# A change to a kernel

A Trainium2 kernel in Tile for eight cores. Each change is traced through the code before it is run; then its result is given, and at the end why.

## The inputs

From the reference program:

~~~python
D_MODEL = 1024
BATCH = 1
SEQ = 512
DEPTH = 1
N_META = 16
BLOCK_Q = 128
RMS_EPS = 1e-6
MLA_HEADS = 16
MLA_Q_RANK = 256
MLA_KV_RANK = 128
MLA_NOPE_DIM = 64
MLA_ROPE_DIM = 32
MLA_V_DIM = 64
MLA_WIDTH = MLA_HEADS * MLA_V_DIM
MLA_SCALE = 1.0 / math.sqrt(MLA_NOPE_DIM + MLA_ROPE_DIM)
ROPE_THETA = 10000.0
FOX_HEADS = 16
FOX_HEAD_DIM = 64
FOX_WIDTH = FOX_HEADS * FOX_HEAD_DIM
FOX_SCALE = 1.0 / math.sqrt(FOX_HEAD_DIM)
IN_SPLITS = (MLA_Q_RANK, MLA_KV_RANK, MLA_ROPE_DIM, MLA_WIDTH,
             FOX_WIDTH, FOX_WIDTH, FOX_WIDTH, FOX_HEADS, FOX_WIDTH,
             D_MODEL, D_MODEL)
IN_WIDTH = sum(IN_SPLITS)
kernel_name = 'hybrid_mla_fox_gated_merge'
_drawn_inputs = setup_float32
def setup_float32(seed: int = 0) -> dict:
    key = jax.random.key(0)
    ks = jax.random.split(key, 13)
    f32 = jnp.float32
    def gain(k, n):
        return 1.0 + 0.1 * jax.random.normal(k, (DEPTH, n), f32)
    def dense(k, fan_in, fan_out):
        return jax.random.normal(k, (DEPTH, fan_in, fan_out), f32) * fan_in ** -0.5
    return {
        'x': jax.random.normal(ks[0], (BATCH, SEQ, D_MODEL), f32),
        'meta_tokens': jax.random.normal(ks[1], (N_META, D_MODEL), f32),
        'pre_norm_g': gain(ks[2], D_MODEL),
        'w_in': dense(ks[3], D_MODEL, IN_WIDTH),
        'fox_forget_b': jax.random.uniform(ks[4], (DEPTH, FOX_HEADS), f32, 1.0, 4.0),
        'mla_q_norm_g': gain(ks[5], MLA_Q_RANK),
        'mla_kv_norm_g': gain(ks[6], MLA_KV_RANK),
        'w_uq': dense(ks[7], MLA_Q_RANK, MLA_HEADS * (MLA_NOPE_DIM + MLA_ROPE_DIM)),
        'w_ukv': dense(ks[8], MLA_KV_RANK, MLA_HEADS * (MLA_NOPE_DIM + MLA_V_DIM)),
        'w_br_mla': dense(ks[9], MLA_WIDTH, D_MODEL),
        'w_br_fox': dense(ks[10], FOX_WIDTH, D_MODEL),
        'w_out': dense(ks[11], D_MODEL, D_MODEL),
        'post_norm_g': gain(ks[12], D_MODEL),
    }
def setup_float32(seed=0):
    import zlib
    import numpy as np
    out = dict(_drawn_inputs(seed))
    spreads = {}
    factors = {}
    for name, (base, spread) in spreads.items():
        noise = np.random.default_rng([zlib.crc32(name.encode()), seed]).standard_normal(out[name].shape)
        drawn = base * np.exp(spread * noise) if base else spread * noise
        out[name] = __import__('jax').numpy.asarray(drawn.astype(out[name].dtype))
    for name, factor in factors.items():
        out[name] = (out[name] * factor).astype(out[name].dtype)
    return out
def setup_inputs():
    return {k: jnp.asarray(v).astype(jnp.bfloat16) for k, v in setup_float32(0).items()}
~~~

## The kernel

This version passes the check below. Parts that the changes do not touch are left out, as marked.

~~~python
import math
import ml_dtypes
import numpy as np
from concourse import bass, bass_isa, mybir
BF = mybir.dt.bfloat16
F32 = mybir.dt.float32
ACT = mybir.ActivationFunctionType
ALU = mybir.AluOpType
AX = mybir.AxisListType
D = 1024
NM = 16
S = 512
L = S + NM
EPS = 1e-6
MLA_SCALE = 1.0 / math.sqrt(96.0)
FOX_SCALE = 0.125
O_LAT, O_ZM, O_FQ, O_FK, O_FV, O_F, O_ZF, O_G = 0, 416, 1440, 2464, 3488, 4512, 4528, 5552
G8 = [list(range(8))]
SHARD = ("core_a", "core_b", "hbm")
def input_shard_spec():
    return {
        "w_uq": (None, None, SHARD),
        "w_ukv": (None, None, SHARD),
        "fox_forget_b": (None, SHARD),
    }
ONES2 = float(np.array([1.0, 1.0], ml_dtypes.bfloat16).view(np.float32)[0])
def _rope_tables():
    half = 16
    inv = 10000.0 ** (-np.arange(half, dtype=np.float64) / half)
    ang = np.arange(L, dtype=np.float64)[:, None] * inv[None, :]
    c, s = np.cos(ang), np.sin(ang)
    ktab = np.concatenate([c, c, -s, s], axis=1).astype(np.float32)
    cq = np.concatenate([c.T, c.T], 0)[:, NM:]
    sq = np.concatenate([-s.T, s.T], 0)[:, NM:]
    qtab = np.concatenate([cq, sq, cq, sq], 0).astype(ml_dtypes.bfloat16)
    return ktab, qtab
def kernel(tc, ins, outs):
    nc = tc.nc
    PE, DVE, SC, GP, SP = nc.tensor, nc.vector, nc.scalar, nc.gpsimd, nc.sync
# ... lines 40 to 43 left out
    qtab_d = nc.inline_tensor(qtab_np, name="qtab_c")
    with tc.block(schedule_with_timeline_sim=True):
# ... lines 46 to 49 left out
        ):
            def T(shape, dt, name):
                return sb.tile(shape, dt, name=name)
            def pbf(name, tag):
                return ps.tile([128, 1024], BF, name=name, tag=tag, bufs=2)
            def pf(name, tag):
                return ps.tile([128, 512], F32, name=name, tag=tag, bufs=2)
            def behind(ins, other):
                tc.add_manual_dep(ins.ins, other.ins.name,
                                  mybir.DependencyInfo(mybir.DependencyClass.NoSync, mybir.DependencyReason.DATA),
                                  reason="issue order")
            def after(ins, other):
                tc.add_manual_dep(ins.ins, other.ins.name,
                                  mybir.DependencyInfo(mybir.DependencyClass.Sync, mybir.DependencyReason.DATA),
                                  reason="load pacing")
            gl = T([11, 128], BF, "gl")
            SC.dma_start(out=gl[0:8, :], in_=ins["pre_norm_g"][0, :].rearrange("(k p) -> k p", p=128))
            SC.dma_start(out=gl[8:10, :], in_=ins["mla_q_norm_g"][0, :].rearrange("(k p) -> k p", p=128))
            SC.dma_start(out=gl[10:11, :], in_=ins["mla_kv_norm_g"][:, :])
            xb = [T([128, D], BF, f"xb{b}") for b in range(4)]
            xo = T([80, D], BF, "xo")
            for b in range(4):
                SP.dma_start(out=xb[b][:], in_=x[0, 128 * b:128 * (b + 1), :])
            SP.dma_start(out=xo[64:80, :], in_=meta[:, :])
            pid = SP.partition_id()
            SP.dma_start(out=xo[0:64, :], in_=x[0, bass.ds(pid * 64, 64), :])
            w_v = w_in[0].rearrange("(k p) n -> p k n", p=128)
            def wload(name, off, n):
                t = T([128, 8, n], BF, name)
                return t, SP.dma_start(out=t[:], in_=w_v[:, :, bass.ds(pid * n + off, n)])
            wfv = T([128, 8, 130], BF, "wfv")
            SP.dma_start(out=wfv[:, :, 0:128], in_=w_v[:, :, bass.ds(pid * 128 + O_FV, 128)])
            SP.dma_start(out=wfv[:, :, 128:130], in_=w_v[:, :, bass.ds(pid * 2 + O_F, 2)])
            fb = T([128, 2], BF, "fb")
            SP.dma_start(out=fb[:], in_=ins["fox_forget_b"][0:1, :].broadcast_to([128, 2]))
            wfk, _ = wload("wfk", O_FK, 128)
            wlat = T([128, 8, 416], BF, "wlat")
            for h in range(2):
                SP.dma_start(out=wlat[:, 4 * h:4 * h + 4, :], in_=w_v[:, 4 * h:4 * h + 4, 0:416])
            ktab = T([80, 64], F32, "ktab")
            SP.dma_start(out=ktab[64:80, :], in_=ktab_d[0:NM, :])
            SP.dma_start(out=ktab[0:64, :], in_=ktab_d[bass.ds(pid * 64 + NM, 64), :])
            wfq, _ = wload("wfq", O_FQ, 128)
            wz = T([128, 8, 256], BF, "wz")
            SP.dma_start(out=wz[:, :, 128:256], in_=w_v[:, :, bass.ds(pid * 128 + O_ZF, 128)])
            SP.dma_start(out=wz[:, :, 0:128], in_=w_v[:, :, bass.ds(pid * 128 + O_ZM, 128)])
            wuq_r = T([128, 2, 192], BF, "wuq_r")
            SP.dma_start(out=wuq_r[:], in_=ins["w_uq"][0].rearrange("(k p) n -> p k n", p=128))
            wukv = T([128, 2, 128], BF, "wukv")
            for w in range(2):
                SP.dma_start(out=wukv[:, w, :].rearrange("p (h c) -> p h c", h=2),
                             in_=ins["w_ukv"][0].rearrange("p (h w c) -> p h w c", h=2, w=2)[:, :, w, :])
            qtab = T([128, S], BF, "qtab")
            SP.dma_start(out=qtab[:], in_=qtab_d[:, :])
            wg, _ = wload("wg", O_G, 256)
            held = []
            wbr = {}
            for nm in ("w_br_fox", "w_br_mla", "w_out"):
                wbr[nm] = T([128, 8, D], BF, nm)
                v = ins[nm][0].rearrange("(k p) n -> p k n", p=128)
                for h in range(4):
                    held.append(SP.dma_start(out=wbr[nm][:, 2 * h:2 * h + 2, :], in_=v[:, 2 * h:2 * h + 2, :]))
            wout = wbr["w_out"]
            gbc = T([128, 256], BF, "gbc")
            xr = T([128, 2, 256], BF, "xr")
            for j in range(4):
                held.append(SP.dma_start(out=gbc[32 * j:32 * j + 32, :],
                            in_=ins["post_norm_g"][0:1, 256 * j:256 * j + 256].broadcast_to([32, 256])))
                held.append(SP.dma_start(out=xr[32 * j:32 * j + 32, :, :],
                                         in_=x[0, bass.ds(pid * 64, 64), 256 * j:256 * j + 256]
                                         .rearrange("(c t) f -> t c f", c=2)))
            for i in range(3, len(held)):
                after(held[i], held[i - 3])
            SC.preload_act_table_set("natural_log_exp_and_others")
            ident = T([128, 128], BF, "ident")
            DVE.memset(ident[:], 1.0)
            GP.affine_select(out=ident[:], in_=ident[:], pattern=[[1, 128]], compare_op=ALU.is_equal, fill=0.0,
                             base=0, channel_multiplier=-1)
            W = T([128, 384], F32, "W")
            DVE.memset(W[:], 1.0)
            GP.affine_select(out=W[:], in_=W[:], pattern=[[1, 384]], compare_op=ALU.is_equal, fill=0.0,
                             base=-128, channel_multiplier=-1)
            identf = W[:, 128:256]
            warm = T([128, 512], BF, "warm")
            DVE.memset(warm[:].bitcast(F32), ONES2)
            wp = pf("warm", "o")
            for _ in range(7):
                PE.matmul(wp[:], lhsT=warm[:, 0:128], rhs=warm[:], start=True, stop=True)
            tri = T([128, L], BF, "tri")
            DVE.memset(tri[:].bitcast(F32), ONES2)
# ... lines 140 to 146 left out
            KF = [T([128, L], BF, f"KF{h}") for h in range(2)]
            QF = [T([128, S], BF, f"QF{h}") for h in range(2)]
            KM = [T([128, L], BF, f"KM{h}") for h in range(2)]
            QM = [T([128, S], BF, f"QM{h}") for h in range(2)]
            VF = T([128, 5, 2, 65], BF, "VF")
            VM = T([128, 5, 2, 65], BF, "VM")
            LF = T([128, 5, 65], BF, "LF")
            PT = {(br, h): T([128, 6 * S], BF, f"P{br}{h}") for br in "fm" for h in range(2)}
            P = {k: t[:, 0:5 * S].rearrange("p (k c) -> p k c", k=5) for k, t in PT.items()}
# ... lines 156 to 167 left out
            sqd = T([128, D], BF, "sqd")
            def square(b, src, n, eng, dst):
                if eng == "A":
                    return SC.activation(out=sqa[0:n, :], in_=src[0:n, :], func=ACT.Square, accum_out=dst)
                return DVE.scalar_tensor_tensor(out=sqd[0:n, :], in0=src[0:n, :], scalar=1.0, in1=src[0:n, :],
                                                op0=ALU.mult, op1=ALU.mult, accum_out=dst)
# ... lines 174 to 178 left out
            gcp = DVE.tensor_copy(out=gT[:], in_=gp[:, 0:11])
            def power(name, src, n, c):
                t = T([128, c], F32, name + "l")
                SC.activation(out=t[0:n, :], in_=src, func=ACT.Ln)
                r = T([128, c], F32, name)
                last = SC.activation(out=r[0:n, :], in_=t[0:n, :], func=ACT.Exp, scale=-0.5)
                return r, last
# ... lines 186 to 220 left out
            lcol = T([128, 4], F32, "lcol")
            SC.activation(out=lcol[:], in_=mcol[:], func=ACT.Ln)
            SC.activation(out=r6[:, 1:5], in_=lcol[:], func=ACT.Exp, scale=-0.5)
            rcol = r6[:, 1:5]
            mown = T([80, 1], F32, "mown")
            DVE.tensor_scalar(out=mown[:], in0=sso[:], scalar1=1.0 / D, scalar2=EPS, op0=ALU.mult, op1=ALU.add)
            rown, _ = power("rown", mown[:], 80, 1)
            mo = T([80, 2], F32, "mo")
            meps = T([80, 1], F32, "meps")
            DVE.tensor_scalar(out=meps[:], in0=mown[:], scalar1=EPS, scalar2=None, op0=ALU.mult)
            R = T([128, L], F32, "R")
            rps0 = pf("rps0", "s")
            rps1 = pf("rps1", "s")
            PE.matmul(rps1[:, 0:NM], lhsT=rown[0:80, 0:1].to_broadcast([80, 128]), rhs=W[0:80, 192:208], start=True,
                      stop=True)
            PE.matmul(rps1[:, 64:69], lhsT=W[:, 112:240], rhs=r6[:, 1:6], start=True, stop=False)
            PE.matmul(rps1[:, 64:69], lhsT=W[:, 240:368], rhs=r6[:, 0:5], start=False, stop=False)
            PE.matmul(rps1[:, 64:65], lhsT=W[0:80, 192:320], rhs=rown[0:80, 0:1], start=False, stop=True)
            rp = T([128, 5], F32, "rp")
            DVE.tensor_copy(out=rp[:], in_=rps1[:, 64:69])
            DVE.tensor_copy(out=R[:, 0:NM], in_=rps1[:, 0:NM])
            rhalf = T([128, 4], F32, "rhalf")
            DVE.tensor_scalar(out=rhalf[:], in0=rcol[:], scalar1=0.5, scalar2=None, op0=ALU.mult)
            fl = T([128, 5, 2], F32, "fl")
            DVE.memset(fl[:, 4, :], 0.0)
            for g in range(2):
                vps = pf(f"vps{g}", "mm")
                kts = (1, 2, 3) if g == 0 else (4, 0)
                for j, kt in enumerate(kts):
                    n = 128 if kt < 4 else 16
                    for k in range(8):
                        PE.matmul(vps[0:n, 130 * j:130 * j + 130], lhsT=uT[:, k, 128 * kt:128 * kt + n], rhs=wfv[:, k, :],
                                  start=k == 0, stop=k == 7)
                for j, kt in enumerate(kts):
                    n = 128 if kt < 4 else 16
                    vv = vps[0:n, 130 * j:130 * j + 128].rearrange("p (h c) -> p h c", h=2)
                    DVE.scalar_tensor_tensor(out=fl[0:n, kt, :], in0=vps[0:n, 130 * j + 128:130 * j + 130],
                                             scalar=rp[0:n, kt:kt + 1], in1=fb[0:n, :], op0=ALU.mult, op1=ALU.add)
                    SC.activation(out=VF[0:n, kt, :, 0:64], in_=vv, func=ACT.Copy, scale=rp[0:n, kt:kt + 1])
            for b in range(4):
                PE.matmul(rps0[:, 128 * b:128 * b + 128], lhsT=r6[:, b + 1:b + 2].to_broadcast([128, 128]), rhs=identf,
                          start=True, stop=True)
            flf = fl[:].rearrange("p a b -> p (a b)")
            ab = T([128, 10], F32, "ab")
            SC.activation(out=ab[:], in_=flf, func=ACT.Abs)
            SC.activation(out=ab[:], in_=ab[:], func=ACT.Exp, scale=-1.0)
            lfa = SC.activation(out=ab[:], in_=ab[:], func=ACT.Ln, bias=1.0)
            lf = T([128, 10], F32, "lf")
            DVE.scalar_tensor_tensor(out=lf[:], in0=flf, scalar=0.0, in1=ab[:], op0=ALU.min, op1=ALU.subtract)
            lfv = lf[:].rearrange("p (a b) -> p a b", b=2)
            lh = T([128, 5, 4], BF, "lh")
            DVE.tensor_copy(out=lh[:, :, 0:2], in_=lfv)
            lfl = DVE.tensor_tensor(out=lh[:, :, 2:4], in0=lfv, in1=lh[:, :, 0:2], op=ALU.subtract)
            DVE.tensor_copy(out=LF[:, :, 64:65], in_=lfv[:, :, 0:1])
            DVE.tensor_copy(out=LF[:, :, 0:1], in_=lfv[:, :, 1:2])
            behind(SC.copy(out=R[:, NM:L], in_=rps0[:]), lfa)
            kps = pf("kps", "w")
            kpm = pf("kpm", "o")
            for k in range(8):
                PE.matmul(kps[:], lhsT=wfk[:, k, :], rhs=uT[:, k, NM:L], start=k == 0, stop=k == 7)
            for k in range(8):
                PE.matmul(kpm[:, 0:NM], lhsT=wfk[:, k, :], rhs=uT[:, k, 0:NM], start=k == 0, stop=k == 7)
            for h in range(2):
                a, b = own0[h]
                ke = DVE.tensor_tensor(out=KF[h][a:b, NM:L], in0=kps[a:b, :], in1=R[a:b, NM:L], op=ALU.mult)
                behind(ke, lfl)
                ke = DVE.tensor_tensor(out=KF[h][a:b, 0:NM], in0=kpm[a:b, 0:NM], in1=R[a:b, 0:NM], op=ALU.mult)
                behind(ke, lfl)
            lat = pf("lat", "o")
            for k in range(8):
                PE.matmul(lat[0:80, 0:416], lhsT=uo[:, k, :], rhs=wlat[:, k, :], start=k == 0, stop=k == 7)
            ln = T([80, 512], BF, "ln")
            kt1 = T([80, 32], F32, "kt1")
            kt2 = T([80, 32], F32, "kt2")
            DVE.scalar_tensor_tensor(out=kt1[:], in0=lat[0:80, 384:416], scalar=rown[0:80, :], in1=ktab[:, 0:32], op0=ALU.mult,
                                     op1=ALU.mult)
            DVE.scalar_tensor_tensor(out=kt2[:, 0:16], in0=lat[0:80, 400:416], scalar=rown[0:80, :], in1=ktab[:, 32:48], op0=ALU.mult,
                                     op1=ALU.mult)
            DVE.scalar_tensor_tensor(out=kt2[:, 16:32], in0=lat[0:80, 384:400], scalar=rown[0:80, :], in1=ktab[:, 48:64], op0=ALU.mult,
                                     op1=ALU.mult)
            DVE.tensor_tensor(out=ln[:, 384:512].rearrange("p (r c) -> p r c", r=4),
                              in0=kt1[:].unsqueeze(1).to_broadcast([80, 4, 32]),
                              in1=kt2[:].unsqueeze(1).to_broadcast([80, 4, 32]), op=ALU.add)
            lsq = wk.tile([128, 256], BF, name="lsq", tag="lsq", bufs=1)
            sq_ = T([80, 2], F32, "lss")
            SC.activation(out=lsq[0:80, :], in_=lat[0:80, 0:256], func=ACT.Square, accum_out=sq_[:, 0:1])
            SC.activation(out=lsq[0:80, 0:128], in_=lat[0:80, 256:384], func=ACT.Square, accum_out=sq_[:, 1:2])
            for j, n in ((0, 256), (1, 128)):
                DVE.scalar_tensor_tensor(out=mo[:, j:j + 1], in0=sq_[:, j:j + 1], scalar=1.0 / n, in1=meps[:],
                                         op0=ALU.mult, op1=ALU.add)
            ro, lro = power("ro", mo[:], 80, 2)
            DVE.tensor_scalar(out=ln[:, 0:256], in0=lat[0:80, 0:256], scalar1=ro[0:80, 0:1], scalar2=None, op0=ALU.mult)
            DVE.tensor_scalar(out=ln[:, 256:384], in0=lat[0:80, 256:384], scalar1=ro[0:80, 1:2], scalar2=None, op0=ALU.mult)
            cps = pf("cps", "o")
            ones = tri[:, 400:528]
            for kt in range(5):
                n = 128 if kt < 4 else 16
                for t in range(kt + 1):
                    m = 128 if t < 4 else 16
                    mk = tri[0:m, 0:n] if t == kt else ones[0:m, 0:n]
                    PE.matmul(cps[0:n, 4 * kt:4 * kt + 4], lhsT=mk, rhs=lh[0:m, t, :], start=t == 0, stop=t == kt)
            ncum = T([128, 5, 2], F32, "ncum")
# ... lines 323 to 329 left out
            for kt in range(5):
                n = 128 if kt < 4 else 16
                qs = max(0, 128 * kt - NM)
                toff = NM if kt == 0 else 0
                PE.matmul(rps[0:65, qs:S], lhsT=LF[0:n, kt, :], rhs=tri[0:n, toff:toff + S - qs], start=kt == 0,
                          stop=kt == 4)
            qps = pf("qps", "w")
            for k in range(8):
                PE.matmul(qps[:], lhsT=wfq[:, k, :], rhs=uT[:, k, NM:L], start=k == 0, stop=k == 7)
            tpl = pbf("tpl", "o")
            for c in range(4):
                PE.transpose(tpl[:, 80 * c:80 * c + 80], ln[:, 128 * c:128 * c + 128], ident[0:80, 0:80])
            lat_tx = T([128, 4, 64], BF, "lat_tx")
            lat_m = T([128, 4, NM], BF, "lat_m")
            tv = tpl[:, 0:320].rearrange("p (c t) -> p c t", c=4)
            DVE.tensor_tensor(out=lat_tx[:, 0:3, :], in0=tv[:, 0:3, 0:64],
                              in1=gT[:, 8:11].unsqueeze(2).to_broadcast([128, 3, 64]), op=ALU.mult)
            lt = DVE.tensor_copy(out=lat_tx[:, 3, :], in_=tv[:, 3, 0:64])
            for d in held[2:5]:
                after(d, lt)
            DVE.tensor_tensor(out=lat_m[:, 0:3, :], in0=tv[:, 0:3, 64:80],
                              in1=gT[:, 8:11].unsqueeze(2).to_broadcast([128, 3, NM]), op=ALU.mult)
            DVE.tensor_copy(out=lat_m[:, 3, :], in_=tv[:, 3, 64:80])
            lat_rx = T([128, 8, 256], BF, "lat_rx")
            with tc.collective(replica_groups=G8, shared_outs=[lat_rx[:]], sems=1, stream="lat") as cc:
                (rs_,) = cc.sems
                inc = cc.remote_dma_broadcast_einops(lat_rx[:], lat_tx[:].rearrange("p c t -> p (c t)"), remote_sem=rs_,
                                                     repeat="R p f -> S p R f")
                cc.wait_inc(rs_, inc, acquire=[lat_rx[:]])
            lrx = lat_rx[:].rearrange("p r (c t) -> p r c t", c=4)
            for h in range(2):
                a, b = own0[h]
                DVE.tensor_tensor(out=QF[h][a:b, :], in0=qps[a:b, :], in1=R[a:b, NM:L], op=ALU.mult)
            SC.activation(out=QF[0][64:65, :], in_=rps[64:65, :], func=ACT.Copy, scale=1.0 / FOX_SCALE)
            qrow = SC.activation(out=QF[1][0:1, :], in_=rps[0:1, :], func=ACT.Copy, scale=1.0 / FOX_SCALE)
            pre = SC.preload_act_table_set("exp_and_others")
            behind(pre, qrow)
            behind(pre, lro)
            szt = T([128, 4, 256], F32, "szt")
            sums = T([128, 4, 4], F32, "sums")
            og = {br: T([128, 4, 128], BF, "og" + br) for br in "fm"}
            otx = T([128, 2, S], BF, "otx")
            orx = T([128, 16, 64], BF, "orx")
            def scores(br, h, Q, K, scale):
                p = P[(br, h)]
                GP.memset(PT[(br, h)][:, S:S + 4 * 640].rearrange("p (k c) -> p k c", c=640)[:, :, 0:112], 0.0)
                for kt in range(5):
                    n = 128 if kt < 4 else 16
                    qs = max(0, 128 * kt - NM)
                    sp = pf(f"s{br}{h}{kt}", "s")
                    last_s[0] = PE.matmul(sp[0:n, 0:S - qs], lhsT=K[:, 128 * kt:128 * kt + n], rhs=Q[:, qs:S], start=True,
                                          stop=True)
                    bias = ncum[0:n, kt, h:h + 1] if br == "f" else 0.0
                    SC.activation(out=p[0:n, kt, qs:S], in_=sp[0:n, 0:S - qs], func=ACT.Exp, scale=scale, bias=bias)
                    w = 112 if kt == 0 else n
                    GP.affine_select(out=p[0:n, kt, qs:qs + w], in_=p[0:n, kt, qs:qs + w], pattern=[[1, w]],
                                     compare_op=ALU.is_ge, fill=0.0, base=NM if kt == 0 else 0, channel_multiplier=-1)
            vcount = []
            last_s = [None]
            def values(br, h, V, zoff, idx, tag="o"):
                p = P[(br, h)]
                op = pf(f"o{br}{h}{len(vcount)}", tag)
                vcount.append(0)
                for qb in range(4):
                    for kt in range(qb + 2):
                        n = 128 if kt < 4 else 16
                        PE.matmul(op[:, 65 * qb:65 * qb + 65], lhsT=p[0:n, kt, 128 * qb:128 * qb + 128],
                                  rhs=V[0:n, kt, h, :], start=kt == 0, stop=kt == qb + 1)
                ov = op[:, 0:260].rearrange("p (q c) -> p q c", c=65)
                rs = wk.tile([128, 4], F32, name=f"rs{br}{h}{len(vcount)}", tag="rs", bufs=2)
                DVE.reciprocal(out=rs[:], in_=ov[:, :, 64])
                SC.copy(out=sums[:, idx, :], in_=ov[:, :, 64])
                for qb in range(4):
                    DVE.scalar_tensor_tensor(out=og[br][:, qb, 64 * h:64 * h + 64], in0=ov[:, qb, 0:64],
                                             scalar=rs[:, qb:qb + 1], in1=szt[:, qb, zoff + 64 * h:zoff + 64 * h + 64],
                                             op0=ALU.mult, op1=ALU.mult)
            onesc = T([128, 1], F32, "onesc")
            DVE.memset(onesc[:], 1.0)
            lot = [None]
            ltp = [None]
            flag = T([1, 1], mybir.dt.int32, "flag")
            SF = T([128, S], F32, "SF")
            SM = T([128, S], F32, "SM")
            ST = T([128, 5, S], F32, "ST")
            def turn(tag, brs):
                for i, br in enumerate(brs):
                    tp = pbf("tpg" + br + tag, tag)
                    for qb in range(4):
                        ltp[0] = PE.transpose(tp[:, 128 * qb:128 * qb + 128], og[br][:, qb, :], ident[:])
                    lot[0] = DVE.tensor_copy(out=otx[:, "fm".index(br), :], in_=tp[:, 0:512])
            def guard():
                sv = sums[:].rearrange("p a b -> p (a b)")
                cl = T([128, 16], F32, "cl")
                ok = T([128, 16], F32, "ok")
                cnt = T([128, 1], F32, "cnt")
                DVE.tensor_scalar(out=cl[:], in0=sv, scalar1=1e-20, scalar2=1e30, op0=ALU.max, op1=ALU.min)
                DVE.scalar_tensor_tensor(out=ok[:], in0=cl[:], scalar=1.0, in1=sv, op0=ALU.mult, op1=ALU.is_equal,
                                         accum_out=cnt[:])
                fp = pf("flg", "mm")
                PE.matmul(fp[0:1, 0:1], lhsT=cnt[:], rhs=onesc[:], start=True, stop=True)
                DVE.tensor_copy(out=flag[:], in_=fp[0:1, 0:1])
                turn("mm", "m")
            def again(last_gate):
                fv = nc.values_load(flag[0:1, 0:1], min_val=0, max_val=2048,
                                    engines=[mybir.EngineType.PE, mybir.EngineType.DVE, mybir.EngineType.Activation,
                                             mybir.EngineType.Pool])
                with tc.If(fv != 2048):
                    for br, h in (("f", 0), ("f", 1), ("m", 0), ("m", 1)):
                        Q, K, V, scale, zoff, i0 = ((QF, KF, VF, FOX_SCALE, 128, 0) if br == "f" else
                                                    (QM, KM, VM, MLA_SCALE, 0, 2))
                        for kt in range(5):
                            n = 128 if kt < 4 else 16
                            qs = max(0, 128 * kt - NM)
                            sp = pf(f"t{br}{h}{kt}", "s")
                            behind(PE.matmul(sp[0:n, 0:S - qs], lhsT=K[h][:, 128 * kt:128 * kt + n], rhs=Q[h][:, qs:S],
# ... lines 445 to 450 left out
                            else:
                                DVE.tensor_scalar(out=ST[0:n, kt, qs:S], in0=sp[0:n, 0:S - qs], scalar1=scale, scalar2=None,
                                                  op0=ALU.mult)
                            w = 112 if kt == 0 else n
                            GP.affine_select(out=ST[0:n, kt, qs:qs + w], in_=ST[0:n, kt, qs:qs + w], pattern=[[1, w]],
                                             compare_op=ALU.is_ge, fill=-1e30, base=NM if kt == 0 else 0,
                                             channel_multiplier=-1)
                        DVE.tensor_tensor(out=SM[:], in0=ST[:, 0, :], in1=ST[:, 1, :], op=ALU.max)
                        for kt in (2, 3, 4):
                            DVE.tensor_tensor(out=SM[:], in0=SM[:], in1=ST[:, kt, :], op=ALU.max)
                        GP.partition_all_reduce(SF[:], SM[:], 128, bass_isa.ReduceOp.max)
                        for kt in range(5):
                            n = 128 if kt < 4 else 16
                            qs = max(0, 128 * kt - NM)
                            DVE.tensor_tensor(out=ST[0:n, kt, qs:S], in0=ST[0:n, kt, qs:S], in1=SF[0:n, qs:S],
                                              op=ALU.subtract)
                            SC.activation(out=P[(br, h)][0:n, kt, qs:S], in_=ST[0:n, kt, qs:S], func=ACT.Exp)
                        values(br, h, V, zoff, i0 + h, "s")
                    turn("s", "fm")
            def ship():
                with tc.collective(replica_groups=G8, shared_outs=[orx[:]], sems=1, stream="o") as cc:
                    (rs_,) = cc.sems
                    inc = cc.remote_dma_broadcast_einops(orx[:].rearrange("p (r b) t -> p r b t", r=8),
                                                         otx[:].rearrange("p b (s t) -> p b s t", s=8),
                                                         remote_sem=rs_, rearrange="R p b S t -> S p R b t")
                    cc.wait_inc(rs_, inc, acquire=[orx[:]])
            scores("f", 0, QF[0], KF[0], FOX_SCALE)
            scores("f", 1, QF[1], KF[1], FOX_SCALE)
            wuq = T([128, 2, 2, 128], BF, "wuq")
            for dst, src, h in (((0, 64), 0, 0), ((64, 96), 64, 0), ((96, 112), 80, 0), ((112, 128), 64, 0),
                                ((0, 32), 160, 1), ((32, 48), 176, 1), ((48, 64), 160, 1), ((64, 128), 96, 1)):
                n = dst[1] - dst[0]
                GP.tensor_copy(out=wuq[:, :, h, dst[0]:dst[1]], in_=wuq_r[:, :, src:src + n])
            ckv = T([128, L], BF, "ckv")
            GP.tensor_copy(out=ckv[:, 0:NM], in_=lat_m[:, 2, :])
            DVE.tensor_copy(out=ckv[:, NM:L].rearrange("p (r t) -> p r t", r=8), in_=lrx[:, :, 2, :])
            for h in range(2):
                a, b = aug[h]
                GP.tensor_copy(out=KM[h][a:b, 0:NM], in_=lat_m[a:b, 3, :])
                GP.tensor_copy(out=KM[h][a:b, NM:L].rearrange("p (r t) -> p r t", r=8), in_=lrx[a:b, :, 3, :])
            for h in range(2):
                qp = pf(f"qp{h}", "mm")
                for c in range(2):
                    PE.matmul(qp[:], lhsT=wuq[:, c, h, :], rhs=lrx[:, :, c, :], start=c == 0, stop=c == 1)
                a, b = own0[h]
                SC.copy(out=QM[h][a:b, :], in_=qp[a:b, :])
                a, b = aug[h]
                DVE.tensor_tensor(out=QM[h][a:b, :], in0=qp[a:b, :], in1=qtab[a:b, :], op=ALU.mult)
            knp = pf("knp", "o")
            wk_n = wukv[:, 0, :]
            PE.matmul(knp[:], lhsT=wk_n, rhs=ckv[:, NM:L], start=True, stop=True)
            knm = pf("knm", "mm")
            PE.matmul(knm[:, 0:NM], lhsT=wk_n, rhs=ckv[:, 0:NM], start=True, stop=True)
            for h in range(2):
                a, b = own0[h]
                if h == 0:
                    SC.copy(out=KM[h][a:b, NM:L], in_=knp[a:b, :])
                else:
                    DVE.tensor_copy(out=KM[h][a:b, NM:L], in_=knp[a:b, :])
                DVE.tensor_copy(out=KM[h][a:b, 0:NM], in_=knm[a:b, 0:NM])
            vmp = pf("vmp", "mm")
            vmt = pf("vmt", "mm")
            for kt in range(5):
                n = 128 if kt < 4 else 16
                dst = vmp[:, 128 * kt:128 * kt + 128] if kt < 4 else vmt[0:n, 0:128]
                PE.matmul(dst, lhsT=ckv[:, 128 * kt:128 * kt + n], rhs=wukv[:, 1, :], start=True, stop=True)
            DVE.tensor_copy(out=VM[:, 0:4, :, 0:64], in_=vmp[:].rearrange("p (k h c) -> p k h c", k=4, h=2))
            DVE.tensor_copy(out=VM[0:16, 4, :, 0:64], in_=vmt[0:16, 0:128].rearrange("p (h c) -> p h c", h=2))
            scores("m", 0, QM[0], KM[0], MLA_SCALE)
            scores("m", 1, QM[1], KM[1], MLA_SCALE)
            for g in range(2):
                zp = pf(f"zp{g}", "w")
                for j in range(2):
                    qb = 2 * g + j
                    for k in range(8):
                        PE.matmul(zp[:, 256 * j:256 * j + 256], lhsT=uT[:, k, NM + 128 * qb:NM + 128 * qb + 128],
                                  rhs=wz[:, k, :], start=k == 0, stop=k == 7)
                th = wk.tile([128, 512], F32, name=f"th{g}", tag="th", bufs=2)
# ... lines 529 to 550 left out
            for j in range(2):
                th = wk.tile([128, 512], F32, name=f"tg{j}", tag="th", bufs=2)
# ... lines 553 to 562 left out
            behind(pre, last_tanh)
            def ybranch(br, w, hf):
                yp = pf(f"y{br}{hf}", "s" if br == "f" else "o")
                for c in range(4):
                    ct = 4 * hf + c
                    for k in range(8):
                        PE.matmul(yp[:, 64 * c:64 * c + 64], lhsT=w[:, k, 128 * ct:128 * ct + 128],
                                  rhs=orx[:, 2 * k + "fm".index(br), :], start=k == 0, stop=k == 7)
                return yp[:, 0:256].rearrange("p (c t) -> p c t", c=4)
# ... lines 572 to 619 left out
~~~

## The check

Each version is built for the chip and then run in the instruction-level simulator with its race detector on. The run must end, and the outputs must be finite and agree with the reference within bounds. A version can fail by a data race, a semaphore race, a deadlock, NaN or inf, wrong values, a read of memory that it has not written, or a refusal by the build. The simulator fills memory that was never written with NaN and refuses most reads of bytes that still belong to an earlier tile. Tile gives a tile its slot at its first write; tiles of one tag take their slots in the order in which the code first writes them, while other ready work may be reordered; a deadlock over slots is found when the kernel is built.

## Change 1, to the kernel above

~~~diff
--- before.py
+++ after.py
@@ -70,6 +70,14 @@
             xo = T([80, D], BF, "xo")
             for b in range(4):
                 SP.dma_start(out=xb[b][:], in_=x[0, 128 * b:128 * (b + 1), :])
+            wuq_r = T([128, 2, 192], BF, "wuq_r")
+            SP.dma_start(out=wuq_r[:], in_=ins["w_uq"][0].rearrange("(k p) n -> p k n", p=128))
+            wukv = T([128, 2, 128], BF, "wukv")
+            for w in range(2):
+                SP.dma_start(out=wukv[:, w, :].rearrange("p (h c) -> p h c", h=2),
+                             in_=ins["w_ukv"][0].rearrange("p (h w c) -> p h w c", h=2, w=2)[:, :, w, :])
+            qtab = T([128, S], BF, "qtab")
+            SP.dma_start(out=qtab[:], in_=qtab_d[:, :])
             SP.dma_start(out=xo[64:80, :], in_=meta[:, :])
             pid = SP.partition_id()
             SP.dma_start(out=xo[0:64, :], in_=x[0, bass.ds(pid * 64, 64), :])
@@ -93,22 +101,14 @@
             wz = T([128, 8, 256], BF, "wz")
             SP.dma_start(out=wz[:, :, 128:256], in_=w_v[:, :, bass.ds(pid * 128 + O_ZF, 128)])
             SP.dma_start(out=wz[:, :, 0:128], in_=w_v[:, :, bass.ds(pid * 128 + O_ZM, 128)])
-            wuq_r = T([128, 2, 192], BF, "wuq_r")
-            SP.dma_start(out=wuq_r[:], in_=ins["w_uq"][0].rearrange("(k p) n -> p k n", p=128))
-            wukv = T([128, 2, 128], BF, "wukv")
-            for w in range(2):
-                SP.dma_start(out=wukv[:, w, :].rearrange("p (h c) -> p h c", h=2),
-                             in_=ins["w_ukv"][0].rearrange("p (h w c) -> p h w c", h=2, w=2)[:, :, w, :])
-            qtab = T([128, S], BF, "qtab")
-            SP.dma_start(out=qtab[:], in_=qtab_d[:, :])
             wg, _ = wload("wg", O_G, 256)
             held = []
             wbr = {}
             for nm in ("w_br_fox", "w_br_mla", "w_out"):
                 wbr[nm] = T([128, 8, D], BF, nm)
                 v = ins[nm][0].rearrange("(k p) n -> p k n", p=128)
-                for h in range(4):
-                    held.append(SP.dma_start(out=wbr[nm][:, 2 * h:2 * h + 2, :], in_=v[:, 2 * h:2 * h + 2, :]))
+                for h in range(8):
+                    held.append(SP.dma_start(out=wbr[nm][:, h, :], in_=v[:, h, :]))
             wout = wbr["w_out"]
             gbc = T([128, 256], BF, "gbc")
             xr = T([128, 2, 256], BF, "xr")
@@ -118,8 +118,8 @@
                 held.append(SP.dma_start(out=xr[32 * j:32 * j + 32, :, :],
                                          in_=x[0, bass.ds(pid * 64, 64), 256 * j:256 * j + 256]
                                          .rearrange("(c t) f -> t c f", c=2)))
-            for i in range(3, len(held)):
-                after(held[i], held[i - 3])
+            for i in range(5, len(held)):
+                after(held[i], held[i - 5])
             SC.preload_act_table_set("natural_log_exp_and_others")
             ident = T([128, 128], BF, "ident")
             DVE.memset(ident[:], 1.0)
@@ -235,7 +235,7 @@
                       stop=True)
             PE.matmul(rps1[:, 64:69], lhsT=W[:, 112:240], rhs=r6[:, 1:6], start=True, stop=False)
             PE.matmul(rps1[:, 64:69], lhsT=W[:, 240:368], rhs=r6[:, 0:5], start=False, stop=False)
-            PE.matmul(rps1[:, 64:65], lhsT=W[0:80, 192:320], rhs=rown[0:80, 0:1], start=False, stop=True)
+            rlast = PE.matmul(rps1[:, 64:65], lhsT=W[0:80, 192:320], rhs=rown[0:80, 0:1], start=False, stop=True)
             rp = T([128, 5], F32, "rp")
             DVE.tensor_copy(out=rp[:], in_=rps1[:, 64:69])
             DVE.tensor_copy(out=R[:, 0:NM], in_=rps1[:, 0:NM])
@@ -243,6 +243,7 @@
             DVE.tensor_scalar(out=rhalf[:], in0=rcol[:], scalar1=0.5, scalar2=None, op0=ALU.mult)
             fl = T([128, 5, 2], F32, "fl")
             DVE.memset(fl[:, 4, :], 0.0)
+            late = []
             for g in range(2):
                 vps = pf(f"vps{g}", "mm")
                 kts = (1, 2, 3) if g == 0 else (4, 0)
@@ -256,10 +257,9 @@
                     vv = vps[0:n, 130 * j:130 * j + 128].rearrange("p (h c) -> p h c", h=2)
                     DVE.scalar_tensor_tensor(out=fl[0:n, kt, :], in0=vps[0:n, 130 * j + 128:130 * j + 130],
                                              scalar=rp[0:n, kt:kt + 1], in1=fb[0:n, :], op0=ALU.mult, op1=ALU.add)
-                    SC.activation(out=VF[0:n, kt, :, 0:64], in_=vv, func=ACT.Copy, scale=rp[0:n, kt:kt + 1])
-            for b in range(4):
-                PE.matmul(rps0[:, 128 * b:128 * b + 128], lhsT=r6[:, b + 1:b + 2].to_broadcast([128, 128]), rhs=identf,
-                          start=True, stop=True)
+                    vf = SC.activation(out=VF[0:n, kt, :, 0:64], in_=vv, func=ACT.Copy, scale=rp[0:n, kt:kt + 1])
+                    if g == 1:
+                        late.append(vf)
             flf = fl[:].rearrange("p a b -> p (a b)")
             ab = T([128, 10], F32, "ab")
             SC.activation(out=ab[:], in_=flf, func=ACT.Abs)
@@ -273,13 +273,19 @@
             lfl = DVE.tensor_tensor(out=lh[:, :, 2:4], in0=lfv, in1=lh[:, :, 0:2], op=ALU.subtract)
             DVE.tensor_copy(out=LF[:, :, 64:65], in_=lfv[:, :, 0:1])
             DVE.tensor_copy(out=LF[:, :, 0:1], in_=lfv[:, :, 1:2])
-            behind(SC.copy(out=R[:, NM:L], in_=rps0[:]), lfa)
             kps = pf("kps", "w")
             kpm = pf("kpm", "o")
             for k in range(8):
-                PE.matmul(kps[:], lhsT=wfk[:, k, :], rhs=uT[:, k, NM:L], start=k == 0, stop=k == 7)
+                km = PE.matmul(kps[:], lhsT=wfk[:, k, :], rhs=uT[:, k, NM:L], start=k == 0, stop=k == 7)
+                behind(km, rlast)
             for k in range(8):
                 PE.matmul(kpm[:, 0:NM], lhsT=wfk[:, k, :], rhs=uT[:, k, 0:NM], start=k == 0, stop=k == 7)
+            for b in range(4):
+                PE.matmul(rps0[:, 128 * b:128 * b + 128], lhsT=r6[:, b + 1:b + 2].to_broadcast([128, 128]), rhs=identf,
+                          start=True, stop=True)
+            behind(SC.copy(out=R[:, NM:L], in_=rps0[:]), lfa)
+            for vf in late:
+                behind(vf, lfa)
             for h in range(2):
                 a, b = own0[h]
                 ke = DVE.tensor_tensor(out=KF[h][a:b, NM:L], in0=kps[a:b, :], in1=R[a:b, NM:L], op=ALU.mult)
@@ -290,6 +296,14 @@
             for k in range(8):
                 PE.matmul(lat[0:80, 0:416], lhsT=uo[:, k, :], rhs=wlat[:, k, :], start=k == 0, stop=k == 7)
             ln = T([80, 512], BF, "ln")
+            lsq = wk.tile([128, 256], BF, name="lsq", tag="lsq", bufs=1)
+            sq_ = T([80, 2], F32, "lss")
+            SC.activation(out=lsq[0:80, :], in_=lat[0:80, 0:256], func=ACT.Square, accum_out=sq_[:, 0:1])
+            SC.activation(out=lsq[0:80, 0:128], in_=lat[0:80, 256:384], func=ACT.Square, accum_out=sq_[:, 1:2])
+            for j, n in ((0, 256), (1, 128)):
+                DVE.scalar_tensor_tensor(out=mo[:, j:j + 1], in0=sq_[:, j:j + 1], scalar=1.0 / n, in1=meps[:],
+                                         op0=ALU.mult, op1=ALU.add)
+            ro, lro = power("ro", mo[:], 80, 2)
             kt1 = T([80, 32], F32, "kt1")
             kt2 = T([80, 32], F32, "kt2")
             DVE.scalar_tensor_tensor(out=kt1[:], in0=lat[0:80, 384:416], scalar=rown[0:80, :], in1=ktab[:, 0:32], op0=ALU.mult,
@@ -301,14 +315,6 @@
             DVE.tensor_tensor(out=ln[:, 384:512].rearrange("p (r c) -> p r c", r=4),
                               in0=kt1[:].unsqueeze(1).to_broadcast([80, 4, 32]),
                               in1=kt2[:].unsqueeze(1).to_broadcast([80, 4, 32]), op=ALU.add)
-            lsq = wk.tile([128, 256], BF, name="lsq", tag="lsq", bufs=1)
-            sq_ = T([80, 2], F32, "lss")
-            SC.activation(out=lsq[0:80, :], in_=lat[0:80, 0:256], func=ACT.Square, accum_out=sq_[:, 0:1])
-            SC.activation(out=lsq[0:80, 0:128], in_=lat[0:80, 256:384], func=ACT.Square, accum_out=sq_[:, 1:2])
-            for j, n in ((0, 256), (1, 128)):
-                DVE.scalar_tensor_tensor(out=mo[:, j:j + 1], in0=sq_[:, j:j + 1], scalar=1.0 / n, in1=meps[:],
-                                         op0=ALU.mult, op1=ALU.add)
-            ro, lro = power("ro", mo[:], 80, 2)
             DVE.tensor_scalar(out=ln[:, 0:256], in0=lat[0:80, 0:256], scalar1=ro[0:80, 0:1], scalar2=None, op0=ALU.mult)
             DVE.tensor_scalar(out=ln[:, 256:384], in0=lat[0:80, 256:384], scalar1=ro[0:80, 1:2], scalar2=None, op0=ALU.mult)
             cps = pf("cps", "o")
@@ -344,9 +350,7 @@
             tv = tpl[:, 0:320].rearrange("p (c t) -> p c t", c=4)
             DVE.tensor_tensor(out=lat_tx[:, 0:3, :], in0=tv[:, 0:3, 0:64],
                               in1=gT[:, 8:11].unsqueeze(2).to_broadcast([128, 3, 64]), op=ALU.mult)
-            lt = DVE.tensor_copy(out=lat_tx[:, 3, :], in_=tv[:, 3, 0:64])
-            for d in held[2:5]:
-                after(d, lt)
+            DVE.tensor_copy(out=lat_tx[:, 3, :], in_=tv[:, 3, 0:64])
             DVE.tensor_tensor(out=lat_m[:, 0:3, :], in0=tv[:, 0:3, 64:80],
                               in1=gT[:, 8:11].unsqueeze(2).to_broadcast([128, 3, NM]), op=ALU.mult)
             DVE.tensor_copy(out=lat_m[:, 3, :], in_=tv[:, 3, 64:80])
@@ -366,7 +370,7 @@
             behind(pre, qrow)
             behind(pre, lro)
             szt = T([128, 4, 256], F32, "szt")
-            sums = T([128, 4, 4], F32, "sums")
+            rsum = T([128, 4, 4], F32, "rsum")
             og = {br: T([128, 4, 128], BF, "og" + br) for br in "fm"}
             otx = T([128, 2, S], BF, "otx")
             orx = T([128, 16, 64], BF, "orx")
@@ -396,12 +400,10 @@
                         PE.matmul(op[:, 65 * qb:65 * qb + 65], lhsT=p[0:n, kt, 128 * qb:128 * qb + 128],
                                   rhs=V[0:n, kt, h, :], start=kt == 0, stop=kt == qb + 1)
                 ov = op[:, 0:260].rearrange("p (q c) -> p q c", c=65)
-                rs = wk.tile([128, 4], F32, name=f"rs{br}{h}{len(vcount)}", tag="rs", bufs=2)
-                DVE.reciprocal(out=rs[:], in_=ov[:, :, 64])
-                SC.copy(out=sums[:, idx, :], in_=ov[:, :, 64])
+                DVE.reciprocal(out=rsum[:, idx, :], in_=ov[:, :, 64])
                 for qb in range(4):
                     DVE.scalar_tensor_tensor(out=og[br][:, qb, 64 * h:64 * h + 64], in0=ov[:, qb, 0:64],
-                                             scalar=rs[:, qb:qb + 1], in1=szt[:, qb, zoff + 64 * h:zoff + 64 * h + 64],
+                                             scalar=rsum[:, idx, qb:qb + 1], in1=szt[:, qb, zoff + 64 * h:zoff + 64 * h + 64],
                                              op0=ALU.mult, op1=ALU.mult)
             onesc = T([128, 1], F32, "onesc")
             DVE.memset(onesc[:], 1.0)
@@ -418,11 +420,11 @@
                         ltp[0] = PE.transpose(tp[:, 128 * qb:128 * qb + 128], og[br][:, qb, :], ident[:])
                     lot[0] = DVE.tensor_copy(out=otx[:, "fm".index(br), :], in_=tp[:, 0:512])
             def guard():
-                sv = sums[:].rearrange("p a b -> p (a b)")
+                sv = rsum[:].rearrange("p a b -> p (a b)")
                 cl = T([128, 16], F32, "cl")
                 ok = T([128, 16], F32, "ok")
                 cnt = T([128, 1], F32, "cnt")
-                DVE.tensor_scalar(out=cl[:], in0=sv, scalar1=1e-20, scalar2=1e30, op0=ALU.max, op1=ALU.min)
+                DVE.tensor_scalar(out=cl[:], in0=sv, scalar1=1e-30, scalar2=1e20, op0=ALU.max, op1=ALU.min)
                 DVE.scalar_tensor_tensor(out=ok[:], in0=cl[:], scalar=1.0, in1=sv, op0=ALU.mult, op1=ALU.is_equal,
                                          accum_out=cnt[:])
                 fp = pf("flg", "mm")
@@ -468,6 +470,7 @@
                         values(br, h, V, zoff, i0 + h, "s")
                     turn("s", "fm")
             def ship():
+                after(held[20], lot[0])
                 with tc.collective(replica_groups=G8, shared_outs=[orx[:]], sems=1, stream="o") as cc:
                     (rs_,) = cc.sems
                     inc = cc.remote_dma_broadcast_einops(orx[:].rearrange("p (r b) t -> p r b t", r=8),
@@ -488,7 +491,7 @@
                 a, b = aug[h]
                 GP.tensor_copy(out=KM[h][a:b, 0:NM], in_=lat_m[a:b, 3, :])
                 GP.tensor_copy(out=KM[h][a:b, NM:L].rearrange("p (r t) -> p r t", r=8), in_=lrx[a:b, :, 3, :])
-            for h in range(2):
+            def qup(h):
                 qp = pf(f"qp{h}", "mm")
                 for c in range(2):
                     PE.matmul(qp[:], lhsT=wuq[:, c, h, :], rhs=lrx[:, :, c, :], start=c == 0, stop=c == 1)
@@ -496,6 +499,7 @@
                 SC.copy(out=QM[h][a:b, :], in_=qp[a:b, :])
                 a, b = aug[h]
                 DVE.tensor_tensor(out=QM[h][a:b, :], in0=qp[a:b, :], in1=qtab[a:b, :], op=ALU.mult)
+            qup(0)
             knp = pf("knp", "o")
             wk_n = wukv[:, 0, :]
             PE.matmul(knp[:], lhsT=wk_n, rhs=ckv[:, NM:L], start=True, stop=True)
@@ -503,11 +507,12 @@
             PE.matmul(knm[:, 0:NM], lhsT=wk_n, rhs=ckv[:, 0:NM], start=True, stop=True)
             for h in range(2):
                 a, b = own0[h]
-                if h == 0:
+                if h == 1:
                     SC.copy(out=KM[h][a:b, NM:L], in_=knp[a:b, :])
                 else:
                     DVE.tensor_copy(out=KM[h][a:b, NM:L], in_=knp[a:b, :])
                 DVE.tensor_copy(out=KM[h][a:b, 0:NM], in_=knm[a:b, 0:NM])
+            qup(1)
             vmp = pf("vmp", "mm")
             vmt = pf("vmt", "mm")
             for kt in range(5):
~~~

### Trace

1. The diff, in order.
 - `wuq_r`, `wukv` and `qtab` loads move ahead of `meta`.
 - Each of three weights loads in eight `[128, 1024]` pieces instead of four; the pacing distance becomes 5.
 - `rlast` names the last `rps1` matmul (tag "s").
 - `late` collects the `g == 1` `VF` copies, which read `vps1` (tag "mm").
 - The `rps0` matmuls and the copy into `R` move after `kps` ("w") and `kpm` ("o"). `km` goes behind `rlast`; each `late` copy goes behind `lfa`.
 - The `lsq`, `sq_`, `mo` and `ro` lines move ahead of `kt1`.
 - The three `after(d, lt)` edges go.
 - `sums` and `rs` become `rsum`, with swapped guard limits.
 - `ship` adds `after(held[20], lot[0])`.
 - `qup(0)` and `qup(1)` surround the `knp`/`knm` work, and the engines of the `knp` copies swap.

2. Moved loads. None of the three uses `pid`; each tile is made by `T(...)` directly before its DMA, and the readers (`GP.tensor_copy` into `wuq`, the `wukv` matmuls, the `qtab` multiply) stay later under the same names. Closed.

3. Weight pieces. `h` runs 0..7 and `wbr[nm][:, h, :]` covers 1024 columns each time, so trips 0, 3 and 7 fill k = 0, 3 and 7, and all eight k are written. `held` has 3 × 8 = 24 weight entries plus 4 × 2 = 8, 32 in all. The pacing gives 5 after 0, 17 after 12, 31 after 26: always backwards, no cycle. `held[20]` is piece 4 of `w_out`, in range.

4. Can `rps0` moving later disturb the tag "s" slots? First writes in code order were `rps1`, then `rps0`, and remain so; two slots hold both. The copy of `rps0` into `R[:, NM:L]` is still traced before the `ke` multiply that reads `R[a:b, NM:L]`. `km` behind `rlast` is PE after PE, and `rlast` needs only `W`, `rown` and earlier matmuls. These moves form no loop.

5. The `late` edges. For `g = 1`, `kts = (4, 0)`, and the second loop traces four readers of one bank, `vps1`:
 - DVE reads `vps[0:16, 128:130]` into `fl[0:16, 4, :]`;
 - `vf` for kt 4 on ScalarE reads `vps[0:16, 0:128]`;
 - DVE reads `vps[0:128, 258:260]` into `fl[:, 0, :]`;
 - `vf` for kt 0 on ScalarE reads `vps[0:128, 130:258]`.
 Both `vf` go into `late`, then `for vf in late: behind(vf, lfa)` makes each wait in issue order for `lfa`. That edge points from an instruction traced early to one traced later. The passing code's `after(d, lt)` has such an edge too, so its direction alone is no refusal.

6. What does `lfa` need? It is the Ln of `ab`; `ab` comes from the Exp, which comes from `SC.activation(out=ab[:], in_=flf, func=ACT.Abs)`. `flf` is all ten columns of `fl`, including `fl[:, 0, :]`, written by the third instruction in step 5. So `lfa` needs the DVE read for kt 0.

7. Does that DVE read need `vf` for kt 4? The columns are disjoint and both only read, so no data edge joins them. However, 260 fp32 columns are 1040 bytes of a 2 KiB bank, and partitions 0 to 15 lie in quadrant 0 of both. The Trainium skill's page "PSUM — Partial Sum Buffer" states that ScalarE and VectorE accesses to one bank and quadrant at once raise a collision, read with read included and disjoint columns included. Tile serialises any same-bank pair of two engines within a tensor, following the traced accesses. Hence DVE kt 0 is put after `vf` kt 4, traced just before it.

8. The loop closes: `vf` kt 4 waits for `lfa`; `lfa` waits through Ln, Exp and Abs for `fl[:, 0, :]`; its writer waits for `vf` kt 4 to leave bank `vps1`. For `vf` kt 0 there is no such loop: no `fl` writer in that bank follows it. For `g = 0`, kt 1, 2, 3 are not in `late`. One trip out of five is enough for a cycle. Had the ordering edge not existed for two reads, the schedule could issue DVE kt 0 first and nothing else would block; the finding rests on read pairs being serialised.

9. `lat` reads. ScalarE squares `lat` in columns 0:256 and 256:384, then DVE reads 384:416. The serial order is now ScalarE first, and neither square needs `kt1` or `kt2`. `meps` is written earlier by DVE, and `mo` is filled at j = 0 and 1 before `power` reads it. No cycle in this bank.

10. Removed `after(d, lt)`: these paced `held[2:5]`, whose tiles have no earlier user, so no data order goes with them.

11. `rsum`. `idx` takes 0..3 and the four quads fill 16 columns, all written before `guard` reads them. A zero sum gives inf, clamped to 1e20, unequal, so `cnt` drops and the fallback is chosen; ordinary sums give reciprocals between 1e-30 and 1e20. The scalar operand `rsum[:, idx, qb:qb + 1]` is `[128, 1]` fp32 in SBUF, legal on VectorE.

12. `held[20]` after `lot[0]`. Only `turn` sets `lot[0]`, also inside `again`'s `tc.If`. Where `ship` and `again` are called is left out, so which copy is meant stays open. `held[25]` and `held[30]` then also wait late; these feed the end of the kernel.

13. `qup`. Tag "mm" first writes are now `qp0`, `knm`, `qp1`, `vmp`, `vmt`. `qp0` is read out by `SC.copy` and the `qtab` multiply, `knm` by the two `KM` copies; `qp1` and `vmp` can take the slots so freed. No reader waits on a later tile of the tag. `QM` and `KM` are complete before `scores("m", ...)`.

14. Weighing. Data placement, indices and slots hold in every printed place. The one fault is the loop of steps 5 to 8, which does not depend on timing: if same-bank reads are ordered, it stands on every schedule and is met when the kernel is built. The open `held[20]` target is second and undecided. The forecast is a deadlock found in scheduling, with doubt remaining on whether read pairs receive an edge.

Verdict before the run: it deadlocks (chance of passing: 36 in 100).

### Result

The version deadlocked.

~~~text
concourse.bass_interp.DeadlockException: Deadlock detected!
Tile zp0_656 (needed by I-657, InstMatmult from kernel.py::531) is waiting for a slot of tag 'w' of pool 'ps' (bufs=2); all of that tag's slots are held by kps_403, qps_486.
If the tiles on a line above must be live at the same time, raise bufs= for their tag or give some of them another tag.
Core 0, ins I-171, InstDMACopy from kernel.py::111 deadlocked waiting for instruction I-1125, InstTensorCopy from kernel.py::421 to complete in instruction I-171
Core 0, ins I-178, InstDMACopy from kernel.py::118 deadlocked waiting for instruction I-171, InstDMACopy from kernel.py::111 to complete in instruction I-178
Core 0, ins I-180, InstDMACopy from kernel.py::118 deadlocked waiting for instruction I-178, InstDMACopy from kernel.py::118 to start in instruction I-180
Core 0, ins I-182, InstDMACopy from kernel.py::118 deadlocked waiting for instruction I-180, InstDMACopy from kernel.py::118 to start in instruction I-182
Core 0, ins I-183, InstDMACopy from kernel.py::116 deadlocked waiting for instruction I-178, InstDMACopy from kernel.py::118 to complete in instruction I-183
Core 0, ins I-389, InstActivation from kernel.py::260 deadlocked waiting for instruction I-395, InstActivation from kernel.py::267 to start in instruction I-389
Core 0, ins I-390, InstTensorScalarPtr from kernel.py::258 deadlocked waiting for instruction I-389, InstActivation from kernel.py::260 to complete in instruction I-390
Core 0, ins I-391, InstActivation from kernel.py::260 deadlocked waiting for instruction I-390, InstTensorScalarPtr from kernel.py::258 to complete in instruction I-391
Core 0, ins I-391, InstActivation from kernel.py::260 deadlocked waiting for instruction I-389, InstActivati
~~~

## Trying a fix

Steps 5 to 8 found it. I-389 is the kt 4 `VF` copy, held for I-395, `lfa`; I-390 is the kt 0 `fl` read of the same bank, held for I-389. Tag 'w' (`kps`, `qps`) and the DMA lines I-171 to I-183 are stuck downstream.

~~~diff
--- before.py
+++ after.py
@@ -255,7 +255,9 @@
                 for j, kt in enumerate(kts):
                     n = 128 if kt < 4 else 16
-                    vv = vps[0:n, 130 * j:130 * j + 128].rearrange("p (h c) -> p h c", h=2)
                     DVE.scalar_tensor_tensor(out=fl[0:n, kt, :], in0=vps[0:n, 130 * j + 128:130 * j + 130],
                                              scalar=rp[0:n, kt:kt + 1], in1=fb[0:n, :], op0=ALU.mult, op1=ALU.add)
+                for j, kt in enumerate(kts):
+                    n = 128 if kt < 4 else 16
+                    vv = vps[0:n, 130 * j:130 * j + 128].rearrange("p (h c) -> p h c", h=2)
                     vf = SC.activation(out=VF[0:n, kt, :, 0:64], in_=vv, func=ACT.Copy, scale=rp[0:n, kt:kt + 1])
                     if g == 1:
~~~

With every `fl` read of a bank traced before its `VF` copies, Abs, Exp and `lfa` no longer depend on a late copy, and both late copies keep their edge. No slot or byte count changes; `vps1` is merely held until after `lfa`, and nothing on the way to `lfa` needs its slot. The remaining risk is `held[20]` waiting for a `lot[0]` that likely lies inside the `tc.If`, a second fault that the first could hide. Chance of passing: 80 in 100.

The patched version passed the check.

The run confirms that the loop is gone and that `after(held[20], lot[0])` hides no second fault in this check; the forecast's placing of that `lot[0]` inside `tc.If` was a guess at left-out call sites, and stays open. The patched version was not run on a chip. The patch cures the fault for the check and keeps both `late` edges. For `g == 0`, which had no loop, it gives up the alternation too: every `VF` copy now follows the bank's last `fl` instruction.

## Why change 1 failed

Tile keeps two engines' accesses to one bank of a tensor in traced order, read against read included. That comes from its bank tracking, and the collision rule that step 7 takes from the Trainium skill is the reason for it. The alternating loop also stands in the passing kernel; there no printed edge held a `VF` copy behind `lfa`, so the bank order ran one way only.

On a chip. The build stops while the instructions are being ordered, so no program exists and nothing reaches a chip.

The trace in hindsight. Steps 5 to 8 decided it. The message prints two links of the loop, and the third, from `lfa` to the kt 0 `fl` instruction, follows from the code. Recounts hold: 260 fp32 columns are 1040 bytes, `held` has 24 + 8 = 32 entries, and `fl` has ten columns.

The doubt in steps 8 and 14, whether two reads of one bank get an edge, is settled by the message. Step 12 left the target of `held[20]` open because the call sites are left out. The message names I-1125, a copy into `otx` that the deadlock itself held up. The patched version keeps `after(held[20], lot[0])` and passes, so that edge was no fault.

To carry over. When an issue-order edge holds one engine's access to a PSUM bank, a read or a write, behind a later instruction, list the other engines' accesses to that bank of the same tensor traced after it, since Tile serialises them, and check that the later instruction needs none of them, directly or through other instructions.
